# A change to a kernel

A Trainium2 kernel in raw Bass. Each change is traced through the code before it is run; then its result is given, and at the end why.

## The inputs

From the reference program:

~~~python
D_MODEL = 1024
BATCH = 1
SEQ = 256
DEPTH = 2
CHUNK = 64
N_MIXERS = 2
HEAD_SIZE = 64
N_HEADS = D_MODEL // HEAD_SIZE
D_FF = 4 * D_MODEL
CONV_WIDTH = 3
D_DECAY_LORA = 64
D_AAA_LORA = 64
D_MV_LORA = 32
D_GATE_LORA = 160
N_CONV_LAYERS = (DEPTH + 1) // 2
N_RWKV_LAYERS = DEPTH // 2
N_VRES = max(N_RWKV_LAYERS - 1, 0)
N_MOD = 6
NORM_EPS = 1e-6
GN_EPS = 64e-5
Q_BLOCK = 128
HEAD_DIM = 64
A_HEADS = D_MODEL // HEAD_DIM
A_KV_HEADS = 4
IDX_HEADS = 8
IDX_DIM = 64
TOPK_MAX = 256
B_HEADS = D_MODEL // HEAD_DIM
D_FF_2 = 4 * D_MODEL
ROPE_THETA = 10000.0
EPS = 1e-6
N_A = DEPTH // 2
N_B = DEPTH - N_A
A_Q = A_HEADS * HEAD_DIM
A_KV = A_KV_HEADS * HEAD_DIM
A_QI = IDX_HEADS * IDX_DIM
A_IN = A_Q + 2 * A_KV + A_QI + IDX_DIM + IDX_HEADS
A_SPLITS = [A_Q, A_Q + A_KV, A_Q + 2 * A_KV, A_Q + 2 * A_KV + A_QI, A_Q + 2 * A_KV + A_QI + IDX_DIM]
B_QK = B_HEADS * HEAD_DIM
B_KV_IN = 2 * B_QK + B_HEADS
_drawn_inputs = setup_inputs
def setup_inputs(seed=0):
    out = dict(first_inputs(seed))
    for name, value in second_inputs(seed + 1).items():
        if name != "x":
            out[name + "_2"] = value
    return out
def setup_inputs(seed=0):
    import zlib
    import numpy as np
    out = dict(_drawn_inputs(seed))
    spreads = {}
    factors = {'rw_w1': 6.603,
     'rw_w2': 5.769,
     'rw_a0': 2.797,
     'rw_a1': 3.127,
     'rw_a2': 2.884,
     'rw_ln_w': 2.964,
     'rw_ln_b': 4.306,
     'g_kv_2': 29.45,
     'g_attn_b_2': 28.976,
     'g_mlp_2': 4.816,
     'g_final_2': 30.468}
    for name, (base, spread) in spreads.items():
        noise = np.random.default_rng([zlib.crc32(name.encode()), seed]).standard_normal(out[name].shape)
        drawn = base * np.exp(spread * noise) if base else spread * noise
        out[name] = __import__('jax').numpy.asarray(drawn.astype(out[name].dtype))
    for name, factor in factors.items():
        out[name] = (out[name] * factor).astype(out[name].dtype)
    return out
~~~

## The kernel

This version passes the check below. Parts that the changes do not touch are left out, as marked.

~~~python
from contextlib import ExitStack
import concourse.bass as bass
import numpy as np
from concourse import mybir
ALU = mybir.AluOpType
ACT = mybir.ActivationFunctionType
F32 = mybir.dt.float32
F32R = mybir.dt.float32r
AX_X = mybir.AxisListType.X
P = 128
SEQ = 256
D = 1024
KT = D // P
# ... lines 14 to 16 left out
HD = 64
HEADS = D // HD
PAIRS = HEADS // 2
CHUNK = 64
CHUNKS = SEQ // CHUNK
# ... lines 22 to 27 left out
DECAY = float(np.exp(-0.5))
# ... lines 29 to 41 left out
CONST_COLS, CONST_AT = {}, [0]
# ... lines 43 to 49 left out
def constant_table():
    t = np.zeros((P, N_CONST), np.float32)
    def put(name, a):
        lo, hi = CONST_COLS[name]
# ... lines 54 to 82 left out
def build(nc, A, out):
    with ExitStack() as ctx:
        sems = {}
        def sem(name):
            if name not in sems:
                sems[name] = ctx.enter_context(nc.semaphore(name))
            return sems[name]
        base = (nc.sbuf_base + 63) // 64 * 64
# ... lines 91 to 99 left out
        FM = [P, KT, SEQ]
# ... lines 101 to 107 left out
        h_hi, h_lo, z_hi, z_lo = (at(n, FM, o, F32R) for n, o in zip(("h_hi", "h_lo", "z_hi", "z_lo"), act_off))
        tmp_off = top[0]
        tmp = new("tmp", FM)
# ... lines 111 to 116 left out
        const = [at(f"const{i}", [P, n], o) for i, (n, o) in enumerate(zip(part_cols, const_off))]
# ... lines 118 to 122 left out
        def c_(name):
            lo, hi = CONST_COLS[name]
            i = max(i for i in range(3) if CONST_AT[i] <= lo)
            return const[i][:, lo - CONST_AT[i]:hi - CONST_AT[i]]
        ident, mean_w, ones_w, head_ones, head_mean, rot_w = (c_(n) for n in ("ident", "mean", "ones", "head_ones", "head_mean", "rot"))
# ... lines 128 to 146 left out
        RW = [at(f"rw{i}", FM, r_off[i]) for i in range(6)]
        rw_r, rw_k, rw_v, rw_c, rw_a, rw_kk = RW
# ... lines 149 to 177 left out
        w_end = scratch_new("w_end", [P, PAIRS, CHUNKS])
# ... lines 179 to 211 left out
        un = [ctx.enter_context(nc.psum_tensor(f"un{i}", [P, 2, SEQ], F32)) for i in range(2)]
# ... lines 213 to 225 left out
        def flat(b):
            return b[:, :, :].rearrange("p a s -> p (a s)")
# ... lines 228 to 279 left out
        def unit_cols(u):
            return max(hi for _, hi, _ in units[u])
        V_VEC, V_X, V_CONV = 0, 1, 5
        V_MLP = [17]
        V_RKV = V_MLP[0] + 16
        V_MLP.append(V_RKV + 12)
        V_A = V_MLP[1] + 16
        V_MLP.append(V_A + 9)
        V_B = V_MLP[2] + 16
        V_MLP.append(V_B + 13)
        V_OUT = V_MLP[3] + 16
        Z_CONV, Z_MLP0, Z_RW, Z_MLP1, Z_A, Z_MLP2, Z_B, Z_MLP3 = 0, 4, 20, 24, 40, 44, 60, 64
        def zf_count(zc):
            return zc + 1 - (UPD if zc >= Z_RW else 0)
        Z_MLP = [Z_MLP0, Z_MLP1, Z_MLP2, Z_MLP3]
# ... lines 295 to 300 stand in the diff
        landed = [sem(f"unit_landed{i}") for i in range(NSTAGE)]
        hi_made, lo_made, unit_done, un_free = (sem(n) for n in ("hi_made", "lo_made", "unit_done", "un_free"))
        VEC_DMAS = 2
        def freed(v):
# ... lines 305 to 320 left out
        wkv_chain = [(step, c, c // 2) for c in range(CHUNKS) for step in ("rhs", "u", "sy")]
# ... lines 322 to 338 left out
        def _(sp):
            sp.dma_start(vec_in[:, 0:2, :], A["vec_table"][0:2 * P].rearrange("(t r) q -> r t q", r=P)).then_inc(vec_loaded, 16)
            sp.dma_start(vec_in[0:N_VEC - 2 * P, 2, :], A["vec_table"][2 * P:]).then_inc(vec_loaded, 16)
            for i in range(2):
                sp.dma_start(const[i][:], A["const_table"][:, CONST_AT[i]:CONST_AT[i + 1]]).then_inc(const_in, 16)
# ... lines 344 to 348 left out
            def load_unit(u):
                if u >= NSTAGE:
                    sp.wait_ge(lo_made, 2 * (u - NSTAGE + 1))
                for lo, hi, src in units[u]:
                    sp.dma_start(stage[u % NSTAGE][:, :, lo:hi], src).then_inc(landed[u % NSTAGE], 32 // len(units[u]))
            for u in range(NU):
# ... lines 355 to 363 left out
                if u == U_MLP[1] + UPD:
                    sp.wait_ge(sem("x_ready"), 8 * N_MLP1 + 8)
                    sp.dma_start(const[2][:], A["const_table"][:, CONST_AT[2]:]).then_inc(const_b_in, 16)
                if u == U_F:
                    sp.wait_ge(sem("x_ready"), 8 * N_MLP2 + 8)
                    sp.dma_start(b_f[:], A["b_f_2"].rearrange("(h a) -> h a", a=1)).then_inc(bf_loaded, 16)
                if u in ada_at:
                    k = ada_at.index(u) + ada_count(ADA_DVE, ADA_FIRST)
# ... lines 372 to 376 left out
            out_v = out[0].rearrange("(a p) d -> p a d", p=P)
            sp.wait_ge(un_free, freed(V_OUT + 3))
            sp.dma_start(out_v, out_tok[:]).then_inc(sem("stored"), 16)
# ... lines 380 to 386 stand in the diff
            sem(n) for n in ("hs_normed", "hs_shifted", "xx_ready", "mix_ready", "mix_hi", "mix_lo"))
        kk0_ready, kksq_ready, ss_done, ss_ready, ss_root = (sem(n) for n in ("kk0_ready", "kksq_ready", "ss_done", "ss_ready", "ss_root"))
        cum_ready, exp_ready, built = (sem(n) for n in ("cum_ready", "exp_ready", "built"))
        g_done, tok_done, tok_out, inv_ready, lak_ready, v_built, end_ready = (
            sem(n) for n in ("g_done", "tok_done", "tok_out", "inv_ready", "lak_ready", "v_built", "end_ready"))
# ... lines 392 to 408 left out
        def _(pool):
            G = nc.gpsimd
# ... lines 411 to 420 left out
            for k, a in enumerate(ADA_POOL):
# ... lines 422 to 432 left out
                G.tensor_tensor(ada_acc[:, a % N_ADA * UC:(a % N_ADA + 1) * UC], w[:, 0, :], w[:, 1, :], ALU.add).then_inc(ada_pool_done, 1)
# ... lines 434 to 443 left out
            for dst, which in ((lora_in_w, 1), (lora_in_a, 4), (lora_in_g, 5)):
# ... lines 445 to 448 left out
                G.tensor_tensor(dst[:], dst[:], tmp[:], ALU.add).then_inc(sem("lora_mixed"), 1)
            pool.wait_ge(sem("lora2_done"), 8)
# ... lines 451 to 470 left out
            def build_ar(p):
                if p >= 2:
                    pool.wait_ge(sem("y_done"), CHUNKS * (p - 1))
# ... lines 474 to 476 left out
                for h, (lo, hi) in enumerate(((0, HD), (HD, P))):
                    o = CHUNK * h
                    nkk = in_chunks(rw_kk, p, lo, hi)
                    G.tensor_copy(m[lo:hi, :, o:o + 1], nkk[:, :, 0:1])
                    link(G.tensor_tensor(m[lo:hi, :, o + 1:o + CHUNK], nkk[:, :, 1:CHUNK], wc[lo:hi, :, 0:CHUNK - 1], ALU.mult))
                G.tensor_tensor(m[:, :, P:P + CHUNK], in_chunks(rw_r, p, 0, P), wc, ALU.mult).then_inc(sem("built"), 1)
            def gate_products(p):
                spread = lambda vec: vecT[:, vec + p:vec + p + 1].to_broadcast([P, SEQ])
                link(G.tensor_tensor(rw_c[:, p, :], rw_r[:, p, :], rw_k[:, p, :], ALU.mult))
                G.tensor_tensor(rw_c[:, p, :], rw_c[:, p, :], spread(VEC_RK), ALU.mult).then_inc(rk_ready, 1)
                G.tensor_tensor(rw_k[:, p, :], g_wkv[:, p, :], spread(VEC_LNW), ALU.mult).then_inc(sem("gate_weighed"), 1)
# ... lines 488 to 490 left out
            for p in range(PAIRS):
                for j in WKV_LEVELS[1:]:
# ... lines 493 to 496 left out
                    G.tensor_tensor(n_m[(j - 1) % 2][:], n_t[:], level_t[:, j, :].unsqueeze(1).to_broadcast([P, CHUNKS, P]), ALU.mult)\
# ... lines 498 to 504 left out
            for step, j in GROUP_POOL:
                if step == "weigh":
                    pool.wait_ge(yc_ready, j + 1)
                    t = slice(*GN_GROUPS[j])
                    G.tensor_tensor(rw_k[:, t, :], y_wkv[:, t, :], rw_k[:, t, :], ALU.mult).then_inc(weighed, 1)
                elif step == "gate":
                    pool.wait_ge(bonus_shifted, j + 1)
                    t = slice(2 * j, 2 * j + 2)
                    G.tensor_tensor(rw_v[:, t, :], rw_v[:, t, :], g_wkv[:, t, :], ALU.mult).then_inc(bonus_gated, 1)
                else:
                    pool.wait_ge(scaled, j + 1)
# ... lines 516 to 521 stand in the diff
                if r == ROPE_KI:
                    pool.wait_ge(sem("ki_loaded"), 1)
                else:
                    pool.wait_ge(un_free, freed(V_A + ROPE_USE[r]))
                if r:
# ... lines 527 to 532 stand in the diff
                if i >= 2:
                    pool.wait_ge(sem("max_ready"), HEADS + i - 1)
# ... lines 535 to 540 stand in the diff
            def split_half(u, s):
                if u >= NU:
                    return
                n = unit_cols(u)
# ... lines 545 to 559 left out
            def load_tables(set_id):
                act.add_instruction(mybir.InstLoadActFuncSet(name=nc.get_next_instruction_name(), engine=mybir.EngineType.Activation,
                                                             ins=[], outs=[], act_func_set_id=set_id))
# ... lines 563 to 579 left out
            def norm_root(n):
# ... lines 581 to 583 left out
                A_(rstd[:, 2, :], rstd[:, 1, :], ACT.Exp, scale=-0.5).then_inc(root_ready, 1)
            def norm_split(base, hi, shift):
                for t in range(KT):
                    act.wait_ge(normed, base + t + 1)
                    if shift is None:
                        A_(hi[:, t, :], tmp[:, t, :], ACT.Copy).then_inc(h_hi_made, 1)
                    else:
                        A_(hi[:, t, :], tmp[:, t, :], ACT.Identity, bias=shift[:, t:t + 1]).then_inc(h_hi_made, 1)
# ... lines 592 to 594 left out
            def evac(u, v, dst, scale=1.0):
                act.wait_ge(unit_done, u + 1)
                A_(dst, un[v % 2][:], ACT.Copy, scale=scale).then_inc(un_free, 1)
            def mlp(m, n_next):
                u, v, zc = U_MLP[m], V_MLP[m], Z_MLP[m]
                for g in range(GROUPS):
                    for j in range(UPD):
                        uu = u + 2 * UPD * g + j
                        act.wait_ge(unit_done, uu + 1)
                        A_(relu_b[j % 2][:], un[(v + j) % 2][:], ACT.Relu).then_inc(relu_ready, 1)
# ... lines 605 to 618 left out
            A_(small[:, 8:16], vecT[:, VEC_C:VEC_C + KT], ACT.Exp, scale=-1.0).then_inc(silu_e, 1)
# ... lines 620 to 637 left out
            for t in range(KT + 2):
                if t < KT:
                    act.wait_ge(hs_normed, t + 1)
                    A_(tmp[:, t, :], tmp[:, t, :], ACT.Identity, bias=mods[1][:, t:t + 1]).then_inc(hs_shifted, 1)
# ... lines 642 to 645 left out
            def wkv_build(p):
                if p:
                    act.wait_ge(built, p)
                A_(w_cum[:], rw_c[:, p, :], ACT.Exp, scale=-DECAY).then_inc(exp_ready, 1)
                A_(w_inv[:], rw_c[:, p, :], ACT.Exp, scale=DECAY).then_inc(exp_ready, 1)
                if p:
                    act.wait_ge(tok_done, 3 * p - 2)
                else:
                    act.wait_ge(sem("bd_zeroed"), 1)
                v = rw_v[:, p, :].rearrange("p (c s) -> p c s", c=CHUNKS)
                A_(v_bd[0:HD, :, 0:CHUNK], v[0:HD], ACT.Copy)
                A_(v_bd[HD:P, :, CHUNK:P], v[HD:P], ACT.Copy).then_inc(v_built, 1)
            def lora1_outs(n):
                if n == 0:
                    load_tables(2)
# ... lines 661 to 663 left out
                elif n == 1:
# ... lines 665 to 668 left out
            def lora2_outs(which):
                dst, vec = ((rw_a, VEC_A0), (rw_c, VEC_W0))[which]
                for t in range(KT):
                    if t % 2 == 0:
                        act.wait_ge(lora2_done, 4 * which + t // 2 + 1)
                    A_(dst[:, t, :], acc[t // 2][:, t % 2, :], ACT.Sigmoid, bias=vecT[:, vec + t:vec + t + 1]).then_inc(lora2_out, 1)
            for j in range(12):
# ... lines 676 to 683 left out
                if j == 7:
                    load_tables(2)
                if 7 <= j <= 8:
                    lora2_outs(j - 7)
                if j == 5:
                    act.wait_ge(lora_mixed, 3)
                    for k in range(4):
                        act.wait_ge(kk0_ready, k + 1)
                        A_(tmp[:, 2 * k:2 * k + 2, :], rw_kk[:, 2 * k:2 * k + 2, :], ACT.Square).then_inc(kksq_ready, 1)
                if j == 6:
                    load_tables(6)
                    for k in range(4):
                        s2 = slice(2 * k, 2 * k + 2)
# ... lines 697 to 711 stand in the diff
                    act.wait_ge(yc_ready, j + 1)
                    A_(rw_kk[:, t, :], y_wkv[:, t, :], ACT.Square).then_inc(ycsq_ready, 1)
                elif step == "root":
# ... lines 715 to 717 left out
                    link(A_(rw_kk[:, t, :], rw_kk[:, t, :], ACT.Exp, scale=-0.5))
# ... lines 719 to 724 left out
            for slot in range(PAIRS + 1):
                for n, (step, p, j, h) in enumerate(wkv_steps(slot)):
                    half = slice(2 * h, 2 * h + 2)
                    if step == "tok":
                        for m, (dst, src) in ((0, (v_tok, un[0])), (1, (b_tok, un[1]))) if h == 0 else ((2, (k_tok, un[0])),):
                            act.wait_ge(tok_done, 3 * p + m + 1)
                            A_(dst[p % 2][:], bank4(src), ACT.Copy).then_inc(tok_out, 1)
                    elif step == "x1":
                        act.wait_ge(x1_done, 2 * p + h + 1)
                        A_(inv_x[:, half, :], bank4(acc[h])[:, 0:2, :], ACT.Copy).then_inc(x1_out, 1)
                        if h == 1 and p + 1 < PAIRS:
                            wkv_build(p + 1)
                    elif step == "t1":
                        act.wait_ge(t1_done, 10 * p + 2 * (j - 1) + h + 1)
                        A_(t1[:, half, :], bank4(acc[h])[:, 0:2, :], ACT.Copy).then_inc(t1_out, 1)
                    elif step == "rhs":
                        act.wait_ge(rhs_done, CHUNKS * p + j + 1)
                        A_(wkv_rhs[:], stat_ps[:, 0, 0:P], ACT.Copy).then_inc(rhs_out, 1)
                    elif step == "u":
                        act.wait_ge(u_done, CHUNKS * p + j + 1)
# ... lines 745 to 752 left out
            act.wait_ge(y_done, CHUNKS * PAIRS)
# ... lines 754 to 762 left out
            def attention(kind, z0):
                b = HEADS * kind
                for i in range(HEADS + 6):
# ... lines 766 to 772 left out
                    if 1 <= i <= HEADS:
                        k = i - 1
                        act.wait_ge(sum_ready, b + k + 1)
                        A_(probs[k % NA][:, QUERY[0]], probs[k % NA][:, QUERY[0]], ACT.Copy, scale=stat[k % NA][:, 4:5]).then_inc(p0_ready, 1)
# ... lines 777 to 787 left out
            def rope_load(u, v, r, n, scale=1.0, signal=None):
# ... lines 789 to 791 left out
                A_(rope_in[r % 2][:, 0:n, :], un[v % 2][:, 0:n, :], ACT.Copy, scale=scale).then_inc(signal or un_free, 1)
            rope_load(U_KI, V_A, ROPE_KI, 1, signal=ki_loaded)
            split(U_KI + 2)
            act.wait_ge(un_free, freed(V_A))
# ... lines 796 to 828 left out
            A_(f_l[:], f_e[:], ACT.Exp, scale=-1.0).then_inc(f_exp, 1)
# ... lines 830 to 837 left out
            for j in range(UPD):
                evac(U_VB + j, V_B + 5 + j, vB_tok[:, :, UC * j:UC * (j + 1)])
                split(U_VB + j + 2)
            for j in range(UPD):
                evac(U_QB + j, V_B + 9 + j, q_fm[:, 2 * j:2 * j + 2, :], scale=HD ** -0.5)
                split(U_QB + j + 2)
            attention(1, Z_B)
            last_splits(U_OB, N_MLP3)
            norm_split(H_BASE[N_MLP3], h_hi, None)
            mlp(3, N_OUT)
        @block.vector
        def _(dve):
# ... lines 850 to 856 left out
            def split_half(u, s):
# ... lines 858 to 862 left out
                V.tensor_tensor(w_lo[u % 2][:, half, 0:n], stage[u % NSTAGE][:, half, 0:n], w_hi[u % 2][:, half, 0:n].bitcast(F32),
                                ALU.subtract).then_inc(lo_made, 1)
# ... lines 865 to 875 left out
            def norm_mul(dst, t, g):
                return V.scalar_tensor_tensor(out=dst[:, t, :], in0=x[:, t, :], scalar=g[:, t:t + 1], in1=rstd[:, 2, :],
                                              op0=ALU.mult, op1=ALU.mult)
# ... lines 879 to 886 stand in the diff
                            ins = V.tensor_tensor(lo[:, k, :], tmp[:, k, :], hi[:, k, :].bitcast(F32), ALU.subtract)
                        else:
                            ins = V.scalar_tensor_tensor(out=lo[:, k, :], in0=tmp[:, k, :], scalar=shift[:, k:k + 1],
                                                         in1=hi[:, k, :].bitcast(F32), op0=ALU.add, op1=ALU.subtract)
                        ins.then_inc(h_lo_made, 1)
            def z_split(zc, j):
                dve.wait_ge(z_hi_made, zc + 1)
                V.tensor_tensor(z_lo[:, 2 * j:2 * j + 2, :], zf[zc % 2][:], z_hi[:, 2 * j:2 * j + 2, :].bitcast(F32),
                                ALU.subtract).then_inc(z_lo_made, 1)
# ... lines 896 to 911 left out
            def mlp(m, gate):
                u, v, zc = U_MLP[m], V_MLP[m], Z_MLP[m]
                for g in range(GROUPS):
                    for j in range(UPD):
# ... lines 916 to 918 left out
                        V.scalar_tensor_tensor(out=zf[k % 2][:], in0=un[(v + j) % 2][:], scalar=0.0, in1=relu_b[j % 2][:],
# ... lines 920 to 939 left out
            V.tensor_copy(vecT[:], flat(un[0])[:, 0:N_VEC]).then_inc(un_free, 1)
            for j in range(2):
                dve.wait_ge(tp_done, 2 + j)
                V.tensor_copy(x[:, 2 * j:2 * j + 2, :], un[(V_X + j) % 2][:]).then_inc(x_ready, 2)
# ... lines 944 to 947 left out
            for j in range(2, 4):
                dve.wait_ge(tp_done, 2 + j)
                V.tensor_copy(x[:, 2 * j:2 * j + 2, :], un[(V_X + j) % 2][:]).then_inc(x_ready, 2)
# ... lines 951 to 991 left out
            for j in range(12):
                if j < 8:
                    split(U_CONV_IN + j + 2)
                else:
# ... lines 996 to 999 left out
                    V.tensor_tensor(u_pad[:, t0:t0 + 2, 2:PADT], un[(V_CONV + j) % 2][:], tmp[:, t0:t0 + 2, :], ALU.mult).then_inc(un_free, 1)
# ... lines 1001 to 1036 left out
            def mix_low(m):
                hi, lo = mix_dst[m // KT]
                dve.wait_ge(mix_hi, m + 1)
                V.tensor_tensor(lo[:, m % KT, :], mixf[:, m % 4, :], hi[:, m % KT, :].bitcast(F32), ALU.subtract).then_inc(mix_lo, 1)
            dve.wait_ge(ada_pool_done, len(ADA_POOL))
            for t in range(KT + 3):
                if t < KT:
                    norm_mul(tmp, t, gain[:, 2, :]).then_inc(hs_normed, 1)
                if 1 <= t <= KT:
# ... lines 1046 to 1048 left out
                    V.tensor_scalar(sq[:, k, 0:1], tmp[:, k, 0:1], -1.0, None, ALU.mult).then_inc(xx_ready, 1)
# ... lines 1050 to 1062 left out
            for j in range(12):
# ... lines 1064 to 1074 left out
                if j == 6:
                    for k in range(4):
                        dve.wait_ge(ss_done, k + 1)
                        V.tensor_scalar(tmp[:, 2 * k:2 * k + 2, :], acc[k][:], 1e-24, None, ALU.max).then_inc(ss_ready, 1)
# ... lines 1079 to 1086 left out
                if j == 9:
# ... lines 1088 to 1090 left out
                    ins.then_inc(cum_ready, 1)
# ... lines 1092 to 1097 left out
            dve.wait_ge(end_ready, 1)
            bc4 = lambda m, n: m.unsqueeze(1).to_broadcast([P, n, m.shape[-1]])
            def group_step(step, j):
# ... lines 1101 to 1106 left out
                if step == "center":
                    dve.wait_ge(gn_mean_done, j + 1)
                    V.tensor_tensor(y_wkv[:, t, :], y_wkv[:, t, :], bank, ALU.subtract).then_inc(yc_ready, 1)
# ... lines 1110 to 1116 left out
            for slot in range(PAIRS + 1):
                for n, (step, p, j, h) in enumerate(wkv_steps(slot)):
                    half, half2 = slice(2 * h, 2 * h + 2), slice(2 * P * h, 2 * P * (h + 1))
                    xt = inv_t[p % 2]
                    if step == "gram":
# ... lines 1122 to 1124 left out
                        V.tensor_tensor(n_t[:, half, :], raw_n, bc4(c_("before"), 2), ALU.mult)
                        V.tensor_tensor(n_m[0][:, half, :], raw_n, bc4(level_t[:, 1, :], 2), ALU.mult)
                        link(V.tensor_tensor(lrb_t[p % 2][:, half, :], acc[h][:, :, P:P + CHUNK], bc4(c_("upto"), 2), ALU.mult))
                        V.tensor_tensor(xt[:, half, :], xt[:, half, :], bc4(ident, 2), ALU.add).then_inc(inv_ready, 1)
                    elif step == "tok":
                        raw_k = acc[2 + h]
                        V.tensor_tensor(lak_t[p % 2][:, half, :], raw_k[:, :, 0:P], bc4(c_("before"), 2), ALU.mult)
                        V.tensor_tensor(lrk_t[p % 2][:, half, :], raw_k[:, :, P:P + CHUNK], bc4(c_("upto"), 2), ALU.mult).then_inc(lak_ready, 1)
                    elif step == "dx":
# ... lines 1134 to 1138 left out
                        V.tensor_tensor(x_, late(flat(un[h])[:, 0:2 * P], j), x_, ALU.add).then_inc(inv_ready, 1)
                    elif step == "sy":
# ... lines 1141 to 1153 left out
                        dve.wait_ge(y_done, CHUNKS * p + c + 1)
                        V.tensor_copy(y_wkv[:, p, CHUNK * c:CHUNK * (c + 1)], misc[:, 0, 0:CHUNK]).then_inc(y_out, 1)
                    for group in GROUP_DVE.get(n, ()) if slot == PAIRS else ():
                        group_step(*group)
            def rw_split(j):
                dve.wait_ge(z_hi_made, Z_RW + j + 1)
                t = slice(2 * j, 2 * j + 2)
                V.tensor_tensor(z_lo[:, t, :], rw_k[:, t, :], z_hi[:, t, :].bitcast(F32), ALU.subtract).then_inc(z_lo_made, 1)
# ... lines 1162 to 1183 left out
            def attention(kind, z0):
                b = HEADS * kind
                for i in range(HEADS + 6):
# ... lines 1187 to 1207 left out
                    if i >= 7 and (i - 7) % 4 == 0:
                        j = (i - 7) // 4
                        dve.wait_ge(pv_done, b + 4 * j + 4)
                        V.tensor_copy(zf[(z0 + j) % 2][:], un[j % 2][:]).then_inc(zf_ready, 1)
# ... lines 1212 to 1273 left out
            V.tensor_scalar(f_z[:], un[V_B % 2][0:HEADS, 0, :], b_f[:, 0:1], None, ALU.add).then_inc(un_free, 1)
            dve.wait_ge(un_free, freed(V_B))
# ... lines 1276 to 1296 left out
            for t in range(KT):
                norm_mul(tmp, t, vecT[:, VEC_GFIN:VEC_GFIN + KT]).then_inc(normed, 1)
            for k in range(4):
                dve.wait_ge(tp_done, 5 + k + 1)
                V.tensor_copy(out_tok[:, k // 2, 512 * (k % 2):512 * (k % 2) + 512],
                              flat(un[(V_OUT + k) % 2])).then_inc(un_free, 1)
        @block.tensor
        def _(pe):
            MM = nc.tensor.matmul
            def three(out, hi_l, lo_l, hi_r, lo_r, start, stop):
                MM(out, hi_l, hi_r, start=start, stop=False, skip_group_check=True)
                MM(out, hi_l, lo_r, start=False, stop=False, skip_group_check=True)
                return MM(out, lo_l, hi_r, start=False, stop=stop, skip_group_check=True)
            def free_bank(v):
                if v >= V_CONV + 2:
                    pe.wait_ge(un_free, freed(v - 2))
            def unit(u, bank, xs, ready=None, tokens=False, first=True, last=True):
                xh, xl = xs
                wh, wl = w_hi[u % 2], w_lo[u % 2]
                for kt in range(KT):
                    if kt % (KT // 2) == 0:
                        pe.wait_ge(lo_made, 2 * u + kt // (KT // 2) + 1)
                    if ready is not None:
                        ready(kt)
                    for m in range(2):
                        s = first and kt == 0 and m == 0
                        if tokens:
                            q = slice(P * m, P * m + P)
                            ins = three(bank[:, m, :], xh[:, kt, q], xl[:, kt, q], wh[:, kt, :], wl[:, kt, :], s, last and kt == KT - 1)
                        else:
                            c = slice(P * m, P * m + P)
                            ins = three(bank[:, m, :], wh[:, kt, c], wl[:, kt, c], xh[:, kt, :], xl[:, kt, :], s, last and kt == KT - 1)
                ins.then_inc(unit_done, 1)
            def sum_squares(n, t):
# ... lines 1331 to 1334 left out
                ins = MM(stat_ps[:, 0, :], mean_w, sq[:, t, :], start=(t == 0), stop=(t == KT - 1))
                if t == KT - 1:
                    ins.then_inc(stat_done, 1)
# ... lines 1338 to 1343 stand in the diff
                    if j:
                        sum_squares(n, 2 * j - 2)
                        sum_squares(n, 2 * j - 1)
# ... lines 1347 to 1353 stand in the diff
                u, v, zc = U_MLP[m], V_MLP[m], Z_MLP[m]
                for g in range(GROUPS):
                    for j in range(UPD):
                        free_bank(v + UPD * g + j)
                        unit(u + 2 * UPD * g + j, un[(v + j) % 2], (h_hi, h_lo), h_ready(H_BASE[n]) if g == 0 and j == 0 else None)
# ... lines 1359 to 1368 left out
            flat0 = flat(un[0])
            for i, n in enumerate((P, P, N_VEC - 2 * P)):
                ins = nc.tensor.transpose(flat0[:, P * i:P * i + n], vec_in[0:n, i, :], ident[0:n, 0:n])
            ins.then_inc(tp_done, 1)
            pe.wait_ge(x_loaded, 16)
            for j in range(4):
# ... lines 1375 to 1378 left out
                for m in range(2):
                    for a in range(QT):
                        ins = nc.tensor.transpose(un[(V_X + j) % 2][:, m, P * a:P * a + P], x_in[:, a, P * (2 * j + m):P * (2 * j + m) + P], ident)
                ins.then_inc(tp_done, 1)
            def ada_sum(c0, c1, k):
# ... lines 1384 to 1386 left out
                for c in (range(c0, c1) if k > 1 else [per * a + m for a in ADA_ORDER for m in range(per)]):
                    a = (N_ADA if k >= 5 else 0) + c * P // UC
                    if a in ADA_PE:
                        pe.wait_ge(silu_ready, 1)
                        pe.wait_ge(ada_first_landed[a], 16)
                        for t in range(KT):
                            ins = MM(misc[:, 0, c:c + 1], ada_first[a][:, t, c * P % UC:c * P % UC + P], c_silu[:, t:t + 1],
# ... lines 1394 to 1422 left out
            def lora2_products(which):
                rows_, w = ((slice(RD, RD + RA), lora_a2), (slice(0, RD), lora_w2))[which]
                for t in range(KT):
# ... lines 1426 to 1431 left out
                    if t % 2:
                        ins.then_inc(lora2_done, 1)
            def mix_done(m0):
                return lambda kt: pe.wait_ge(mix_lo, m0 + kt + 1)
            for j in range(12):
# ... lines 1437 to 1450 left out
                if j == 9:
                    for t in range(KT):
# ... lines 1453 to 1456 left out
                        if t % 2:
                            ins.then_inc(lora2_done, 1)
# ... lines 1459 to 1477 left out
            for slot in range(PAIRS + 1):
                for n, (step, p, j, h) in enumerate(wkv_steps(slot)):
# ... lines 1480 to 1512 left out
                    elif step == "dx":
# ... lines 1514 to 1517 left out
                        for c in half:
                            if j < WKV_LEVELS[-1]:
                                MM(early(bank4(acc[2 + h])[:, c % 2, :], j), xt[:, c, :], early(t1[:, c, :], j), start=True, stop=True)
                            ins = MM(late(bank4(un[h])[:, c % 2, :], j), t1[:, c, :], late(xt[:, c, :], j), start=True, stop=True)
                        ins.then_inc(dx_done, 1)
                    else:
                        c, i, q = j, CHUNKS * p + j, p % 2
                        before = state[(c - 1) % 2]
                        if step == "rhs":
                            out_ = stat_ps[:, 0, 0:P]
                            if c:
                                pe.wait_ge(state_ready, (CHUNKS - 1) * p + c)
                                MM(out_, ar[q][:, c, 0:P], before[:], start=True, stop=False)
                            MM(out_, lak_t[q][:, c, :], v_tok[q][:, c, :], start=(c == 0), stop=True).then_inc(rhs_done, 1)
                        elif step == "u":
                            pe.wait_ge(rhs_out, i + 1)
                            pe.wait_ge(inv_ready, 12 * p + 11 + h)
                            MM(stat_ps[:, 0, 0:P], xt[:, c, :], wkv_rhs[:], start=True, stop=True).then_inc(u_done, 1)
                        else:
                            pe.wait_ge(u_out, i + 1)
                            if c < CHUNKS - 1:
                                MM(stat_ps[:, 0, 0:P], b_tok[q][:, c, :], wkv_u[:], start=True, stop=False)
                                MM(stat_ps[:, 0, 0:P], k_tok[q][:, c, :], v_tok[q][:, c, :], start=False, stop=True).then_inc(s_done, 1)
                            if i:
                                pe.wait_ge(y_out, i)
                            y = misc[:, 0, 0:CHUNK]
                            if c:
                                MM(y, before[:], ar[q][:, c, P:P + CHUNK], start=True, stop=False)
                            MM(y, wkv_u[:], lrb_t[q][:, c, :], start=(c == 0), stop=False)
                            MM(y, v_tok[q][:, c, :], lrk_t[q][:, c, :], start=False, stop=True).then_inc(y_done, 1)
                    for group in GROUP_PE.get(n, ()) if slot == PAIRS else ():
                        group_step(*group)
            pe.wait_ge(y_out, CHUNKS * PAIRS)
# ... lines 1551 to 1556 stand in the diff
                if r:
                    pe.wait_ge(rope_done, r)
                MM(misc[:, 0:n, :], rot_w, rope_in[r % 2][:, 0:n, :], start=True, stop=True).then_inc(rot_done, 1)
            def attention(kind, k_of, v_of):
                b = HEADS * kind
                for i in range(-3, HEADS + 1):
                    k = i + 3
                    if k < HEADS:
                        lo = HD * (k % 2)
# ... lines 1566 to 1569 left out
                        for qt in range(QT):
                            ins = MM(flat(acc[k % 4])[:, QUERY[qt]], q_fm[lo:lo + HD, k // 2, P * qt:P * qt + P], k_of(k)[:, 0:KEYS[qt]], start=True, stop=True)
                        ins.then_inc(qk_done, 1)
                    if 0 <= i < HEADS:
# ... lines 1574 to 1577 left out
                        dst = flat((stat_ps, misc)[i % 2])
                        for n in range(PACK // P):
                            ins = nc.tensor.transpose(dst[:, P * n:P * n + P], probs[i % NA][:, P * n:P * n + P], ident)
                        ins.then_inc(pt_done, 1)
                    if i >= 1:
                        h = i - 1
                        lo = HD * (h % 2)
                        pe.wait_ge(pt_out, b + h + 1)
                        if h % 4 == 0 and h >= 8:
                            pe.wait_ge(zf_ready, zf_count((Z_A, Z_B)[kind] + h // 4 - 2))
                        o = un[h // 4 % 2][lo:lo + HD, h // 2 % 2, :]
                        pt = probs_t[h % 2]
# ... lines 1590 to 1603 stand in the diff
                for kt in range(KT):
                    ins = three(bank[:, 1, IDX_HEADS * a:IDX_HEADS * (a + 1)], h_hi[:, kt, q], h_lo[:, kt, q], wh[:, kt, P:KI_COLS],
                                wl[:, kt, P:KI_COLS], False, kt == KT - 1)
            ins.then_inc(unit_done, 1)
            def a_unit(k, tokens=False):
                free_bank(V_A + k)
                unit(U_KI + k, un[(V_A + k) % 2], h_tiles, tokens=tokens)
            def index_scores(qt):
# ... lines 1612 to 1615 left out
                for h in range(IDX_HEADS):
                    lo = HD * (h % 2)
                    ins = MM(acc[2 * (h // 4) + h % 2][:, h // 2 % 2, 0:KEYS[qt]], qi_fm[lo:lo + HD, h // 2, P * qt:P * qt + P],
                             ki_fm[lo:lo + HD, 0, 0:KEYS[qt]], start=True, stop=True)
                ins.then_inc(score_done, 1)
            a_unit(1)
            rot(ROPE_KI, 1, V_A)
            a_unit(2)
            rot(ROPE_QI, 2, V_A + 1)
            a_unit(3)
            rot(ROPE_QI + 1, 2, V_A + 2)
            a_unit(4, tokens=True)
            rot(ROPE_K, 2, V_A + 3)
# ... lines 1629 to 1632 left out
            rot(ROPE_Q, 2, V_A + 5)
            a_unit(7)
            rot(ROPE_Q + 1, 2, V_A + 6)
            a_unit(8)
            rot(ROPE_Q + 2, 2, V_A + 7)
            rot(ROPE_Q + 3, 2, V_A + 8)
            pe.wait_ge(kdup_ready, KV_HEADS)
            pe.wait_ge(score_relu, QT * IDX_HEADS // 2)
            group = HEADS // KV_HEADS
# ... lines 1642 to 1653 stand in the diff
                free_bank(V_B + 1 + j)
                unit(U_KB + j, un[(V_B + 1 + j) % 2], h_tiles)
            pe.wait_ge(f_ready, 1)
            for a in range(QT):
                ins = nc.tensor.transpose(misc[:, 0, HEADS * a:HEADS * (a + 1)], f_cum[:, P * a:P * a + P], ident[0:HEADS, 0:HEADS])
            ins.then_inc(cumq_ready, 1)
            for r in range(8):
                if r >= 4:
                    pe.wait_ge(cumk_ready, r - 3)
                for m in range(2):
                    ins = MM(acc[r % 4][:, m, :], ident[0:HEADS, 2 * r + m:2 * r + m + 1].to_broadcast([HEADS, P]), f_neg[:], start=True, stop=True)
                ins.then_inc(f_bcast, 1)
            for j in range(UPD):
                free_bank(V_B + 5 + j)
                unit(U_VB + j, un[(V_B + 5 + j) % 2], h_tiles, tokens=True)
            for j in range(UPD):
                free_bank(V_B + 9 + j)
                unit(U_QB + j, un[(V_B + 9 + j) % 2], (z_hi, z_lo), h_ready(H_BASE["B_q"]) if j == 0 else None)
# ... lines 1672 to 1677 stand in the diff
                free_bank(V_OUT + k)
                for n in range(4):
                    t = 4 * (k % 2) + n
                    ins = nc.tensor.transpose(bank4(un[(V_OUT + k) % 2])[:, n, :], tmp[:, t, P * (k // 2):P * (k // 2) + P], ident)
# ... lines 1682 to 1697 left out
~~~

## The check

Each version is built for the chip and then run in the instruction-level simulator with its race detector on. The run must end, and the outputs must be finite and agree with the reference within bounds. A version can fail by a data race, a semaphore race, a deadlock, NaN or inf, wrong values, a read of memory that it has not written, or a refusal by the build. The simulator fills memory that was never written with NaN and refuses most reads of bytes that still belong to an earlier tile.

## Change 1, to the kernel above

~~~diff
--- before.py
+++ after.py
@@ -295,6 +295,7 @@
         N_CONV, N_MLP0, N_RW, N_MLP1, N_FIN1, N_A, N_MLP2, N_B, N_MLP3, N_OUT = range(10)
         N_MLP = [N_MLP0, N_MLP1, N_MLP2, N_MLP3]
         H_BASE = {N_CONV: 0, N_MLP0: 8, N_MLP1: 16, N_A: 24, N_MLP2: 32, N_B: 40, "B_q": 48, N_MLP3: 56}
+        H_ODD_ON_POOL = [H_BASE[n] for n in (N_A, N_MLP2, N_B, N_MLP3)]
         ROPE_USE = (0, 1, 2, 3, 5, 6, 7, 8)
         ROPE_KI, ROPE_QI, ROPE_K, ROPE_Q, N_ROPE = 0, 1, 3, 4, 8
         const_in, const_b_in, x_loaded, vec_loaded, lora_loaded, bf_loaded = (sem(n) for n in ("const_in", "const_b_in", "x_loaded", "vec_loaded", "lora_loaded", "bf_loaded"))
@@ -380,7 +381,7 @@
             sp.wait_ge(sem("stored"), 16)
         tp_done, x_ready = sem("tp_done"), sem("x_ready")
         sq_ready, stat_done, log_done, ms_ready, root_ready = (sem(n) for n in ("sq_ready", "stat_done", "log_done", "ms_ready", "root_ready"))
-        normed, h_hi_made, h_lo_made = (sem(n) for n in ("normed", "h_hi_made", "h_lo_made"))
+        normed, h_hi_made, h_lo_made, h_odd_made = (sem(n) for n in ("normed", "h_hi_made", "h_lo_made", "h_odd_made"))
         zf_ready, z_hi_made, z_lo_made, relu_ready = (sem(n) for n in ("zf_ready", "z_hi_made", "z_lo_made", "relu_ready"))
         lora_mixed, lora1_done, lora1_out, lora2_done, lora2_out = (sem(n) for n in ("lora_mixed", "lora1_done", "lora1_out", "lora2_done", "lora2_out"))
         hs_normed, hs_shifted, xx_ready, mix_ready, mix_hi, mix_lo = (
@@ -516,6 +517,11 @@
                     pool.wait_ge(bonus_gated, GN_GROUPS[j][0] // 2 + 1)
                     t = slice(*GN_GROUPS[j])
                     G.tensor_tensor(rw_k[:, t, :], rw_k[:, t, :], rw_v[:, t, :], ALU.add).then_inc(group_done, 1)
+            def odd_lows(n):
+                for k in range(1, KT, 2):
+                    pool.wait_ge(h_hi_made, H_BASE[n] + k + 1)
+                    G.tensor_tensor(h_lo[:, k, :], tmp[:, k, :], h_hi[:, k, :].bitcast(F32), ALU.subtract).then_inc(h_odd_made, 1)
+            odd_lows(N_A)
             pool.wait_ge(const_b_in, 16)
             for r in range(N_ROPE):
                 n = 1 if r == ROPE_KI else 2
@@ -527,6 +533,8 @@
                     pool.wait_ge(sem("rope_done"), r)
                 G.tensor_tensor(rope_c[:, 0:n, :], rope_in[r % 2][:, 0:n, :], c_("cos").unsqueeze(1).to_broadcast([P, n, SEQ]), ALU.mult)\
                     .then_inc(sem("cos_done"), 1)
+            odd_lows(N_MLP2)
+            odd_lows(N_B)
             for i in range(HEADS):
                 if i == 0:
                     pool.wait_ge(sem("cumk_ready"), 8)
@@ -535,6 +543,7 @@
                 for qt in range(QT):
                     ins = G.tensor_tensor(head_bias[i % 2][:, QUERY[qt]], causal[:, QUERY[qt]], cum_k[:, i, 0:KEYS[qt]], ALU.add)
                 ins.then_inc(sem("bias_ready"), 1)
+            odd_lows(N_MLP3)
         @block.scalar
         def _(act):
             A_ = nc.scalar.activation
@@ -697,15 +706,17 @@
                         act.wait_ge(ss_ready, k + 1)
                         link(A_(sq[:, s2, :], tmp[:, s2, :], ACT.Ln))
                         A_(sq[:, s2, :], sq[:, s2, :], ACT.Exp, scale=-0.5).then_inc(ss_root, 1)
+                if j == 9:
+                    load_tables(6)
+                    act.wait_ge(cum_ready, 1)
+                    act.wait_ge(lora2_done, 12)
+                    A_(w_end[:], rw_c[:].rearrange("p t (c s) -> p t c s", c=CHUNKS)[:, :, :, CHUNK - 1], ACT.Exp, scale=-DECAY).then_inc(end_ready, 1)
+                    wkv_build(0)
                 if j == 10:
-                    load_tables(6)
                     act.wait_ge(sem("rw_ready"), 1)
                     for k in range(4):
                         act.wait_ge(lora2_done, 8 + k + 1)
                         A_(g_wkv[:, 2 * k:2 * k + 2, :], acc[k][:], ACT.Copy).then_inc(lora2_out, 1)
-                    act.wait_ge(cum_ready, 1)
-                    A_(w_end[:], rw_c[:].rearrange("p t (c s) -> p t c s", c=CHUNKS)[:, :, :, CHUNK - 1], ACT.Exp, scale=-DECAY).then_inc(end_ready, 1)
-                    wkv_build(0)
             def group_step(step, j):
                 if step == "square":
                     t = slice(*GN_GROUPS[j])
@@ -879,8 +890,15 @@
             def norm_split(base, g, shift, hi, lo):
                 for t in range(KT + 2):
                     if t < KT:
+                        if base == H_BASE["B_q"] and t % 2:
+                            dve.wait_ge(h_odd_made, KT // 2 * H_ODD_ON_POOL.index(H_BASE[N_B]) + t // 2 + 1)
                         norm_mul(tmp, t, g).then_inc(normed, 1)
-                    if t >= 2:
+                    if t >= 2 and base in H_ODD_ON_POOL:
+                        if t % 2 == 0:
+                            k = t - 2
+                            dve.wait_ge(h_hi_made, base + k + 1)
+                            V.tensor_tensor(lo[:, k, :], tmp[:, k, :], hi[:, k, :].bitcast(F32), ALU.subtract).then_inc(h_lo_made, 2)
+                    elif t >= 2:
                         k = t - 2
                         dve.wait_ge(h_hi_made, base + k + 1)
                         if shift is None:
@@ -1338,6 +1356,10 @@
             def norm_stats(n):
                 for t in range(KT):
                     sum_squares(n, t)
+            def keep_warm(v, n):
+                free_bank(v)
+                for _ in range(n):
+                    MM(flat(un[v % 2]), ident, const[0][:, 0:2 * SEQ], start=True, stop=True)
             def last_units(u, n, ready, first=True):
                 for j in range(UPD):
                     unit(u + j, acc[j], (z_hi, z_lo), ready if j == 0 else None, first=first)
@@ -1347,7 +1369,12 @@
                 sum_squares(n, KT - 2)
                 sum_squares(n, KT - 1)
             def h_ready(base):
-                return lambda kt: pe.wait_ge(h_lo_made, base + kt + 1)
+                def ready(kt):
+                    if kt % 2 and base in H_ODD_ON_POOL:
+                        pe.wait_ge(h_odd_made, KT // 2 * H_ODD_ON_POOL.index(base) + kt // 2 + 1)
+                    else:
+                        pe.wait_ge(h_lo_made, base + kt + 1)
+                return ready
             def z_ready(zc):
                 return lambda kt: pe.wait_ge(z_lo_made, zc + kt // 2 + 1) if kt % 2 == 0 else None
             def mlp(m, n, n_next):
@@ -1551,6 +1578,7 @@
             group_step("mean", 4)
             group_step("var", 4)
             last_units(U_RWO, N_MLP1, z_ready(Z_RW))
+            keep_warm(V_MLP[1], 6)
             mlp(1, N_MLP1, N_FIN1)
             def rot(r, n, v):
                 pe.wait_ge(un_free, freed(v))
@@ -1590,14 +1618,15 @@
                         MM(o[:, 0:P], v_of(h, 0), pt[:, 0, :], start=True, stop=True, skip_group_check=True)
                         MM(o[:, P:2 * P], v_of(h, 0), pt[:, 1, :], start=True, stop=False, skip_group_check=True)
                         MM(o[:, P:2 * P], v_of(h, 1), pt[:, 2, :], start=False, stop=True, skip_group_check=True).then_inc(pv_done, 1)
+            keep_warm(V_A, 5)
             norm_stats(N_A)
+            keep_warm(V_A, 4)
             h_tiles = (h_hi, h_lo)
-            free_bank(V_A)
             pe.wait_ge(lo_made, 2 * U_KI + 2)
             wh, wl = w_hi[U_KI % 2], w_lo[U_KI % 2]
             bank = un[V_A % 2]
             for kt in range(KT):
-                pe.wait_ge(h_lo_made, H_BASE[N_A] + kt + 1)
+                h_ready(H_BASE[N_A])(kt)
                 three(bank[:, 0, :], wh[:, kt, 0:P], wl[:, kt, 0:P], h_hi[:, kt, :], h_lo[:, kt, :], kt == 0, kt == KT - 1)
             for a in range(QT):
                 q = slice(P * a, P * a + P)
@@ -1642,12 +1671,13 @@
             attention(0, lambda h: k_dup[HD * (h % 2):HD * (h % 2) + HD, h // group, :],
                       lambda h, s: vA_tok[:, s, HD * (h // group):HD * (h // group) + HD])
             last_units(U_OA, N_MLP2, z_ready(Z_A))
+            keep_warm(V_MLP[2], 6)
             mlp(2, N_MLP2, N_B)
-            free_bank(V_B)
+            keep_warm(V_B, 6)
             pe.wait_ge(lo_made, 2 * U_F + 2)
             wh, wl = w_hi[U_F % 2], w_lo[U_F % 2]
             for kt in range(KT):
-                pe.wait_ge(h_lo_made, H_BASE[N_B] + kt + 1)
+                h_ready(H_BASE[N_B])(kt)
                 ins = three(un[V_B % 2][:, 0, :], wh[:, kt, 0:P], wl[:, kt, 0:P], h_hi[:, kt, :], h_lo[:, kt, :], kt == 0, kt == KT - 1)
             ins.then_inc(unit_done, 1)
             for j in range(UPD):
@@ -1672,6 +1702,7 @@
             pe.wait_ge(un_free, freed(V_B + 12))
             attention(1, lambda h: kB_fm[HD * (h % 2):HD * (h % 2) + HD, h // 2, :], lambda h, s: vB_tok[:, s, HD * h:HD * h + HD])
             last_units(U_OB, N_MLP3, z_ready(Z_B))
+            keep_warm(V_MLP[3], 6)
             mlp(3, N_MLP3, N_OUT)
             pe.wait_ge(normed, 64 + KT)
             for k in range(4):
~~~

### Trace

1. The hunks, in order.
   - `H_ODD_ON_POOL` = [24, 32, 40, 56].
   - A new semaphore `h_odd_made`.
   - Pool gains `odd_lows(n)`: reads `tmp`, `h_hi`; writes odd tiles of `h_lo`. It is called for N_A before the rope loop, for N_MLP2 and N_B after it, and for N_MLP3 after the bias loop.
   - ACT: the `w_end` exp and `wkv_build(0)` move from j == 10 to j == 9. `load_tables(6)` moves with them, and `lora2_done >= 12` is new.
   - DVE `norm_split`: only even lows for the four bases, with increment 2; the `B_q` pass waits on `h_odd_made`.
   - PE: `keep_warm` is defined, `h_ready` is split by parity, two direct `h_lo_made` waits become `h_ready(...)(kt)`, and `keep_warm` is called six times, with V = V_MLP[1], V_A twice, V_MLP[2], V_B and V_MLP[3].

2. Counts of `h_lo_made`. For N_A (base 24), DVE runs t = 0..9 and takes k = 0, 2, 4, 6 with +2 each, giving 26, 28, 30, 32. PE at kt = 0 waits 25, met by 26. At kt = 4 it waits 29, met only once k = 4 raises 28 to 30. At kt = 6 it waits 31, met by 32. Every base still ends 8 higher, so base 48 (`B_q`) starts from 48 and takes the old branch with +1.

3. Counts of `h_odd_made`. Pool adds 4 per call, ending at 4, 8, 12 and 16. PE waits `4 * index + kt // 2 + 1`: for N_A kt = 1 gives 1 and kt = 7 gives 4; for N_MLP3 kt = 7 gives 12 + 3 + 1 = 16. Only Pool increments it, in order of the calls, so no other increment can meet a wait.

4. Is the value right? Pool computes `tmp - h_hi` without a shift. ACT's printed call for N_MLP3 passes `None`, and the new DVE branch also omits the shift for all four bases. The N_A, N_MLP2 and N_B calls are left out. They belong to the second block, whose gains are plain `g_*_2` inputs, and nothing printed gives them a shift.

5. RAW on Pool. `h_hi_made >= base + k + 1` follows ACT's read of `tmp[:, k]`, which followed `normed`. Both the DVE write of `tmp` and the ACT write of `h_hi` are therefore complete before Pool reads. The old `h_lo` bytes are protected exactly as far as `h_hi`: Pool starts after ACT has overwritten `h_hi` of that tile, and ACT could do that only after the root that follows PE's preceding work.

6. WAR on `tmp`: who overwrites an odd tile while Pool reads it? The immediate successor of N_B is `B_q`, which also writes `tmp`. At t = 1 DVE waits 4*2 + 0 + 1 = 9, at t = 7 it waits 12, exactly Pool's N_B counts. Even tiles were read by DVE itself, whose later waits on `h_hi_made` cover those reads, as they did already. Later norms start after `root_ready`, behind PE statistics that come after the units consuming all odd lows. Buffers laid over `tmp` cannot be listed, because the layout is left out; ACT's `rope_load` waits on `unit_done`, and the first unit consumes `h_odd_made` 4.

7. Can Pool's queue deadlock? `odd_lows(N_A)` needs ACT's N_A pass, before any rope work. The rope loop needs units after N_A. N_MLP2 and N_B lows come after rope, and the bias loop waits on `cumk_ready` 8, which needs U_F, which needs N_B lows already issued. N_MLP3 comes after the last bias, `max_ready` up to HEADS + 14, inside attention 1. The queue order matches the dataflow. A Pool write of SBUF from two SBUF inputs is legal, and no PSUM is touched.

8. `keep_warm` banks. V_MLP[1] = 45, V_A = 61, V_MLP[2] = 70, V_B = 86, V_MLP[3] = 99, so the banks are un[1], un[1], un[0], un[0], un[1]. Each call waits `freed(v - 2)`, the prior unit use of the same bank. For 61 that is 59, the last MLP1 unit on un[1]. One output is 512 fp32 = 2 KiB, one bank.

9. The WKV and attention uses of `un` are not counted by `un_free`. After WKV, un[1] is read by ACT and DVE for tok, dx and possibly group steps. `last_units(U_RWO, ..., z_ready(Z_RW))` makes PE wait for all `z_lo_made` of that block, which lie behind the group normalisation results. After attention, DVE's copies of un[0] and un[1] raise `zf_ready`, and the z splits behind them are awaited by `last_units` for U_OA and U_OB. No reader remains when the warm matmuls start.

10. Does the junk leak? In `unit`, the first matmul has `start=True`, which the Trainium skill's PSUM page says clears the written bits over the whole 2 KiB bank in the written quadrants. For V_A the token half uses `start=False` throughout, but `three(bank[:, 0, :], ..., kt == 0, ...)` with 128 columns of weights cleared all four quadrants first, so `bank[:, 1, ...]` is overwritten, not added to. V_B restarts at kt == 0 likewise. The second V_A call comes after `norm_stats` and before that start.

11. Operands of `keep_warm`: `ident` and `const[0][:, 0:512]` are fp32, like `mean_w` and `sq`. The width of `const[0]` is left out; the first four printed 128-wide names alone would fill 512 columns. Its DMA is the first on `const_in`. Nothing printed rewrites it.

12. ACT's move. `rw_ready` no longer precedes `wkv_build(0)`. The exps read `rw_c`, closed by `cum_ready`. `v_bd` reads `rw_v[:, 0, :]`, whose evacuation is left out. If unit j = 8 produces it on ACT, it precedes `lora2_outs(1)` on that queue; if on DVE, it precedes the scan. DVE's scan must consume those sigmoids, so `cum_ready` lies behind either.

13. Does j == 9 block? PE's third LoRA product is at its own j == 9, raising `lora2_done` to 12; it needs the accumulators that ACT released at j = 7 and 8. DVE raises `cum_ready` at j == 9. Neither printed block needs ACT's j == 10 block. The `bd_zeroed` producer and the `rw_ready` producer are left out, as are the scratch bytes under `w_cum`, `w_inv`, `v_bd`. The new wait on 12 covers LoRA weights PE may be reading. Copy at j == 10 works in any table set, because the ScalarE page puts it in every set.

14. Weighing. No printed count, bank or order fails. The riskiest access is ACT's earlier write of the WKV scratch without `rw_ready`; `cum_ready` and `lora2_done >= 12` are its guard, though the layout behind them is unseen. The other tight spot, `tmp` between N_B and `B_q`, is closed by `dve.wait_ge(h_odd_made, ...)`. The forecast is a pass, with a data race on scratch as the main alternative.

Verdict before the run: it passes the check (chance of passing: 77 in 100).

### Result

The version passed the check.

## Why change 1 passed

A near version failed with a data race:

~~~text
RaceCondition: Single-core race (core 0)
WRITE(tmp_62) without proper synchronization with prior op READ(tmp_62) which is Pool instruction #316, but this WRITE is only synchronized with Pool instructions through #315.
Prior Instruction I-1232 :  PL TensorTensor wait:S[h_hi_made]>=42 out=[dt.float32r@h_lo_59_set+256:[[2048, 128], [1, 256]]] in=[dt.float32@tmp_62_set+256:[[2048, 128], [1, 256]], dt.float32@h_hi_58_set+256:[[2048, 128], [1, 256]]] op=AluOpType.subtract  update:S[h_odd_made]++1
[cut]
~~~

From that version to this one:

~~~diff
--- before.py
+++ after.py
@@ -707,13 +707,15 @@
                         link(A_(sq[:, s2, :], tmp[:, s2, :], ACT.Ln))
                         A_(sq[:, s2, :], sq[:, s2, :], ACT.Exp, scale=-0.5).then_inc(ss_root, 1)
+                if j == 9:
+                    load_tables(6)
+                    act.wait_ge(cum_ready, 1)
+                    act.wait_ge(lora2_done, 12)
+                    A_(w_end[:], rw_c[:].rearrange("p t (c s) -> p t c s", c=CHUNKS)[:, :, :, CHUNK - 1], ACT.Exp, scale=-DECAY).then_inc(end_ready, 1)
+                    wkv_build(0)
                 if j == 10:
-                    load_tables(6)
                     act.wait_ge(sem("rw_ready"), 1)
                     for k in range(4):
                         act.wait_ge(lora2_done, 8 + k + 1)
                         A_(g_wkv[:, 2 * k:2 * k + 2, :], acc[k][:], ACT.Copy).then_inc(lora2_out, 1)
-                    act.wait_ge(cum_ready, 1)
-                    A_(w_end[:], rw_c[:].rearrange("p t (c s) -> p t c s", c=CHUNKS)[:, :, :, CHUNK - 1], ACT.Exp, scale=-DECAY).then_inc(end_ready, 1)
-                    wkv_build(0)
             def group_step(step, j):
                 if step == "square":
@@ -889,4 +891,6 @@
                 for t in range(KT + 2):
                     if t < KT:
+                        if base == H_BASE["B_q"] and t % 2:
+                            dve.wait_ge(h_odd_made, KT // 2 * H_ODD_ON_POOL.index(H_BASE[N_B]) + t // 2 + 1)
                         norm_mul(tmp, t, g).then_inc(normed, 1)
                     if t >= 2 and base in H_ODD_ON_POOL:
~~~

The easiest place to break is `tmp` between the N_B pass and the `B_q` pass. Before the change, the printed low-half code in `norm_split` ran on DVE, the engine that also overwrites `tmp`. Now `odd_lows(N_B)` has Pool read the odd tiles.

The near version's message names Pool instruction #316, I-1232. It waits `h_hi_made` >= 42 = 40 + 1 + 1, so it is N_B tile k = 1, reading `tmp` at offset 256. The later write was ordered with Pool only through #315. The cut message does not name the writer. It is likely DVE's `norm_mul(tmp, t, g)` for `B_q` at t = 1, because the inserted lines guard exactly that write. The other hunk of the diff moves ACT work in the earlier `j` loop and adds no wait between Pool's N_B reads and a later write of `tmp`.

The passing version puts `dve.wait_ge(h_odd_made, ...)` before that write. `H_ODD_ON_POOL.index(H_BASE[N_B])` is 2, so t = 1, 3, 5, 7 wait for 9, 10, 11, 12. Pool raises those values when its reads of N_B tiles 1, 3, 5, 7 complete. Even tiles are read by DVE itself. `B_q` writes `z_hi` and `z_lo`, so `tmp` is what the two passes share here.

The deciding rule comes from the message: a write must be synchronized with the prior read on the other engine. The counts come from the code.

The trace in hindsight. The forecast was right. Step 6 decided it: it asked who overwrites an odd tile while Pool reads it and closed that with 4*2 + 0 + 1 = 9 at t = 1 and 12 at t = 7, which recount correctly. Step 14 ranked this place second, yet it is the one where the near version failed.

Steps 4, 6, 12 and 13 leaned on left-out calls, layouts or producers, and step 11 guessed at the width and column order of `const[0]`. The pass settles those doubts for the simulated run only: no race, hang, unwritten read or out-of-bound value was reported. The chip was not run.

To carry over. When part of a buffer's readers moves to another engine, find the next writer of that buffer and check that it waits for the moved reads' completion.
